# A change to a kernel

A Trainium2 kernel in Tile. Each change is traced through the code before it is run; then its result is given, and at the end why.

## The inputs

From the reference program:

~~~python
D_MODEL = 1024
BATCH = 1
SEQ = 1024
DEPTH = 1
EPS = 1e-6
POOL_WINDOWS = (2, 4, 8, 16)
N_POOL_GROUPS = len(POOL_WINDOWS)
POOL_WIDTH = D_MODEL // 2
POOL_GC = POOL_WIDTH // N_POOL_GROUPS
HEAD_DIM = 64
N_Q_HEADS = (D_MODEL // 2) // HEAD_DIM
N_KV_HEADS = 2
GROUP = N_Q_HEADS // N_KV_HEADS
ATTN_WIDTH = N_Q_HEADS * HEAD_DIM
KV_WIDTH = N_KV_HEADS * HEAD_DIM
WINDOW = 128
BLOCK = 128
NEG_INF = -1e30
ROPE_THETA = 500000.0
ROT_DIM = HEAD_DIM // 4
N_BRANCHES = 2
GATE_WIDTH = N_BRANCHES * D_MODEL
IN_SPLITS = (POOL_WIDTH, POOL_WIDTH + ATTN_WIDTH, POOL_WIDTH + ATTN_WIDTH + KV_WIDTH,
             POOL_WIDTH + ATTN_WIDTH + 2 * KV_WIDTH)
IN_WIDTH = POOL_WIDTH + ATTN_WIDTH + 2 * KV_WIDTH + GATE_WIDTH
D_FF = 4 * D_MODEL
kernel_name = "hybrid_pool_swa_sink_gated_block"
_drawn_inputs = setup_inputs
def setup_inputs(seed: int = 0) -> dict:
    key = jax.random.key(seed)
    ks = jax.random.split(key, 16)
    nrm = jax.random.normal
    f32 = jnp.float32
    def gain(k):
        return 1.0 + 0.1 * nrm(k, (DEPTH, D_MODEL), f32)
    return {
        "x": nrm(ks[0], (BATCH, SEQ, D_MODEL), f32),
        "g_mix_pre": gain(ks[1]),
        "w_in": nrm(ks[2], (DEPTH, D_MODEL, IN_WIDTH), f32) * D_MODEL ** -0.5,
        "b_in": 0.02 * nrm(ks[3], (DEPTH, IN_WIDTH), f32),
        "w_pool": nrm(ks[4], (DEPTH, N_POOL_GROUPS, POOL_GC, POOL_GC), f32) * POOL_GC ** -0.5,
        "pool_scale": 1.0 + 0.1 * nrm(ks[5], (DEPTH, POOL_WIDTH), f32),
        "attn_sinks": 0.5 * nrm(ks[6], (DEPTH, N_Q_HEADS), f32),
        "w_branch_pool": nrm(ks[7], (DEPTH, POOL_WIDTH, D_MODEL), f32) * POOL_WIDTH ** -0.5,
        "w_branch_attn": nrm(ks[8], (DEPTH, ATTN_WIDTH, D_MODEL), f32) * ATTN_WIDTH ** -0.5,
        "w_out": nrm(ks[9], (DEPTH, D_MODEL, D_MODEL), f32) * D_MODEL ** -0.5,
        "g_mix_post": gain(ks[10]),
        "g_mlp_pre": gain(ks[11]),
        "w_up": nrm(ks[12], (DEPTH, D_MODEL, D_FF), f32) * D_MODEL ** -0.5,
        "w_down": nrm(ks[13], (DEPTH, D_FF, D_MODEL), f32) * D_FF ** -0.5,
        "g_mlp_post": gain(ks[14]),
    }
def setup_inputs(seed=0):
    import zlib
    import numpy as np
    out = dict(_drawn_inputs(seed))
    spreads = {}
    factors = {'b_in': 3.3, 'attn_sinks': 8.0}
    for name, (base, spread) in spreads.items():
        noise = np.random.default_rng([zlib.crc32(name.encode()), seed]).standard_normal(out[name].shape)
        drawn = base * np.exp(spread * noise) if base else spread * noise
        out[name] = __import__('jax').numpy.asarray(drawn.astype(out[name].dtype))
    for name, factor in factors.items():
        out[name] = (out[name] * factor).astype(out[name].dtype)
    return out
~~~

## The kernel

This version passes the check below. Parts that the changes do not touch are left out, as marked.

~~~python
import numpy as np
from contextlib import ExitStack, nullcontext
import concourse.bass as bass
import concourse.tile as tile
from concourse import mybir
from concourse._compat import with_exitstack
F32 = mybir.dt.float32
F32R = mybir.dt.float32r
AF = mybir.ActivationFunctionType
ALU = mybir.AluOpType
AX = mybir.AxisListType
P = 128
S = 1024
D = 1024
NT = S // P
# ... lines 16 to 19 left out
NH = 8
# ... lines 21 to 27 left out
C_ID = 0
C_MASK = C_ID + P
C_CNT = C_MASK + 2 * P
C_N = C_CNT + 16
V_G = 0
V_BU = V_G + 8
V_BG = V_BU + 4
# ... lines 35 to 41 stand in the diff
    nc = tc.nc
    act, dve, pool, pe = nc.scalar, nc.vector, nc.gpsimd, nc.tensor
    cp = ctx.enter_context(tc.tile_pool(name="cp", bufs=1))
    bcp = ctx.enter_context(tc.tile_pool(name="bcp", bufs=2))
    st = ctx.enter_context(tc.tile_pool(name="st", bufs=3))
    wp = ctx.enter_context(tc.tile_pool(name="wp", bufs=6))
    sp = ctx.enter_context(tc.tile_pool(name="sp", bufs=3))
    psa_pool = tc.tile_pool(name="psa", bufs=1, space=bass.MemoryType.PSUM)
    psum = {"pool": psa_pool.__enter__(), "bufs": {"sc": 2, "mm": 4}}
    z_dram, y_dram, u_dram, s_dram = (spill[i:j] for i, j in ((0, 16), (16, 20), (20, 24), (24, 28)))
    cnt = [0]
    def nm(s):
        cnt[0] += 1
        return f"{s}_{cnt[0]}"
    def stage(shape):
        return st.tile([P] + shape, F32, tag="st", name=nm("st"))
# ... lines 58 to 61 left out
    ga_ = ctx.enter_context(tc.tile_pool(name="ga", bufs=6))
    ap_pool = tc.tile_pool(name="ap", bufs=1)
    ap_ = ap_pool.__enter__()
    def at(tag, bufs, shape, dt=F32):
        return ap_.tile([P] + shape, dt, tag=tag, name=nm(tag), bufs=bufs)
    def bank(tag, shape=None):
        return psum["pool"].tile([P] + (shape or [512]), F32, tag=tag, name=nm(tag), bufs=psum["bufs"][tag])
    def small(n=8, tag="sm"):
        return sp.tile([P, n], F32, tag=tag, name=nm(tag))
# ... lines 71 to 74 left out
    def split(hi, lo, src, eng=dve, first=None):
        if first is None:
            act.copy(hi, src)
# ... lines 78 to 80 left out
    def rsqrt(out_r, sums, n):
        s = small()
        act.activation(s[:, :n], sums, AF.Sqrt, scale=1.0 / D, bias=eps)
        ms = small()
        dve.tensor_scalar(ms[:, :n], sums, 1.0 / D, EPS, ALU.mult, ALU.add)
        r = small()
        dve.reciprocal(r[:, :n], s[:, :n])
        t = small()
        if n == 1:
            dve.scalar_tensor_tensor(t[:, :1], r[:, :1], r[:, :1], ms[:, :1], ALU.mult, ALU.mult)
        else:
            dve.tensor_tensor(t[:, :n], r[:, :n], r[:, :n], ALU.mult)
            dve.tensor_tensor(t[:, :n], t[:, :n], ms[:, :n], ALU.mult)
        dve.tensor_scalar(t[:, :n], t[:, :n], -0.5, 1.5, ALU.mult, ALU.add)
        dve.tensor_tensor(out_r, r[:, :n], t[:, :n], ALU.mult)
    ROOT_D = D ** -0.5
    def rsqrt_sum(out_r, a, b, n=1):
        s = small()
        ms = small()
        if n == 1:
            act.activation(s[:, :1], a, AF.Sqrt, bias=b)
            dve.tensor_tensor(ms[:, :1], a, b, ALU.add)
        else:
            dve.tensor_tensor(ms[:, :n], a, b, ALU.add)
            act.activation(s[:, :n], ms[:, :n], AF.Sqrt)
        r = small()
        dve.reciprocal(r[:, :n], s[:, :n])
        t = small()
        if n == 1:
            dve.scalar_tensor_tensor(t[:, :1], r[:, :1], r[:, :1], ms[:, :1], ALU.mult, ALU.mult)
        else:
            dve.tensor_tensor(t[:, :n], r[:, :n], r[:, :n], ALU.mult)
            dve.tensor_tensor(t[:, :n], t[:, :n], ms[:, :n], ALU.mult)
        dve.tensor_scalar(t[:, :n], t[:, :n], -0.5, 1.5, ALU.mult, ALU.add)
        dve.tensor_tensor(out_r, r[:, :n], t[:, :n], ALU.mult)
    cst = cp.tile([P, C_N], F32, name="cst")
    vec = cp.tile([P, V_N], F32, name="vec")
    snk = cp.tile([P, NH], F32, name="snk")
    nsnk = cp.tile([P, NH], F32, name="nsnk")
    r1 = cp.tile([P, NT], F32, name="r1")
# ... lines 121 to 127 left out
    warm = small(1, "warm")
    act.activation(warm, eps, AF.Identity)
    ident = cst[:, C_ID:C_ID + P]
    from_prev = cst[:, C_MASK:C_MASK + P].bitcast(mybir.dt.uint32)
    own_t = cst[:, C_MASK + P:C_MASK + 2 * P]
    neg = pad[:, :1]
    def bcast(src, n):
        t = bcp.tile([P, 1024], F32, tag="bc", name=nm("bc"))
        nc.sync.dma_start(t[:, :n], src.unsqueeze(0).broadcast_to([P, n]))
# ... lines 137 to 143 left out
    def mm_in(f, th, k, a=0, b=512):
        for j, (wh, xh) in enumerate(PASSES):
            pe.matmul(b_in[f, th][:, a:b], w_in_of(f, k, wh), xs_[k][th][:, xh, a:b],
                      start=k == 0 and j == 0 and a == 0, stop=k == NK - 1 and j == 2)
    b_in = {}
    for f in (0, 2):
        t = bank("sc", [2, 512])
        b_in[f, 0], b_in[f + 1, 0] = t[:, 0, :], t[:, 1, :]
    bz = bank("mm")
    for f in (4, 5):
        b_in[f, 0] = bank("mm")
    for j in range(9):
        pe.matmul(bz, zeros[:, :P], zeros, start=j == 0, stop=j == 8)
    def scaled(k, th, xs, a=0, b=512):
        t, gk = xs_[k][th], vec[:, V_G + k:V_G + k + 1]
        act.activation(t[:, 0, a:b], xs[:, a:b], AF.Identity, scale=gk)
        dve.scalar_tensor_tensor(t[:, 1, a:b], xs[:, a:b], gk, f32(t[:, 0, a:b]), ALU.mult, ALU.subtract)
    ssq = sp.tile([P, NT], F32, name="ssq", bufs=1)
    def square_row(n, t):
        nc.sync.dma_start(t, x[n])
# ... lines 164 to 176 stand in the diff
        nc.sync.dma_start(tables[th][:NR], rot[th])
    with tc.manual_schedule(engines={mybir.EngineType.PE}):
        for k in range(NK):
            if k % 2 == 0:
                xs = at("s4", 4, [S])
                wkv.append(ga_.tile([P, 2, 2, 256], F32R, tag="ga", name=nm("wkv")))
            xk = xs[:, k % 2 * 512:(k % 2 + 1) * 512]
            ws = stage([768]) if k else ws_first
            if k == 0:
                nc.sync.dma_start(vec, vecs)
# ... lines 187 to 192 left out
            xs_.append([xp.tile([P, 2, 512], F32R, tag="x", name=nm("x")) for _ in range(2)])
            q = wslot([2, 512]) if k < 6 else ga_.tile([P, 2, 512], F32R, tag="ga", name=nm("wq"))
            kv = wkv[-1]
            wq.append(q)
# ... lines 197 to 204 left out
            if k == 0:
                for a in (0, 256):
                    for f in range(4):
                        mm_in(f, 0, k, a, a + 256)
            elif k < 6:
                for f in range(4):
                    mm_in(f, 0, k)
# ... lines 212 to 223 stand in the diff
                xs = flat(yy.tile([P, 2, 512], F32, tag="y", name=nm("xs")))
# ... lines 225 to 232 stand in the diff
        a, b = pre[h] = stage([2, 2, 256]), stage([2, 2, 256])
        for t, c in ((a, 0), (b, 2)):
            for i in range(2):
                nc.sync.dma_start(t[:, i].rearrange("p m (k n) -> p m k n", n=P),
                                  w_ba[4 * h + i:4 * h + i + 3:2, :, c:c + 2, :].rearrange("m p k n -> p m k n"))
    def presum(h):
        (a11, a21), (a12, a22) = ([flat(t[:, i]) for i in range(2)] for t in pre[h])
        if h in summed:
            dve.tensor_tensor(a11, a22, a11, ALU.subtract)
            dve.tensor_tensor(a12, a12, a11, ALU.subtract)
            presum_store(h)
        else:
            dve.tensor_tensor(a22, a21, a22, ALU.add)
            dve.tensor_tensor(a21, a11, a21, ALU.subtract)
            summed.add(h)
# ... lines 248 to 251 left out
            nc.sync.dma_start(s_dram[2 * h:2 * h + 2, :, 256 * j:256 * j + 256].rearrange("m p c -> p m c"), t)
    presum_load(0)
    khi = at("khi", 1, [S], F32R)
    klo = at("klo", 1, [S], F32R)
# ... lines 256 to 261 stand in the diff
        elif f == 0:
            raw_q[th] = [yy.tile([P, 2, 512], F32, tag="y", name=nm("q")) if th else at("qkv", 3, [2, 512])]
        elif f == 2:
            raw_q[th].append(at("qkv", 3, [2, 512]))
    def raw_of(f, th):
# ... lines 267 to 275 stand in the diff
        turned[th] = [at("s4", 4, [2, 512])[:NR] for _ in range(2)]
        for i, o in enumerate(turned[th]):
            eng.tensor_tensor(o, t, tab[:NR, i, :].unsqueeze(1).broadcast_to([NR, 2, 512]), ALU.mult)
# ... lines 279 to 283 left out
    def rows_in(q, th, dst, m):
        for i, a, b, to in MOVES:
            q.dma_start(dst[to:to + b - a], raw_r[th][16 * m + a:16 * m + b, i, :])
    def keys_rest(q, th):
        t = raw_k[th] = at("s4", 4, [2, 512])[:, 0, :]
# ... lines 289 to 295 stand in the diff
    def split_v(src, tag, bufs):
        t = at(tag, bufs, [6, HD], F32R)
        pool.memset(f32(t[:, ::5, :]), 0.0)
        split(t[:, 1::3, :], t[:, 2:4, :], src, pool, pool)
        return flat(t)
    def split_q(n):
        qt = qts[n] = at("qt", 2, [2, 512], F32R)
        for i, src in enumerate(raw_q[n // 4]):
            hi, lo = (qt[:, h, i * 256:(i + 1) * 256].rearrange("p (m k) -> p m k", k=P) for h in range(2))
            split(hi, lo, src[:, :, n % 4 * P:(n % 4 + 1) * P])
    def post_v(n):
        b = bank("mm")
        t = tv[:, n * P:(n + 1) * P]
        pe.transpose(b[:, :P], t, ident)
        act.copy(t, b[:, :P])
        vf, old = (tv[:, i * P:(i + 1) * P].rearrange("p (h d) -> p h d", d=HD) for i in (n, max(n - 1, 0)))
        vs[n] = split_v(vf, "v", 4)
        if n:
            dv = at("df", 1, [2, HD])
            pool.tensor_tensor(dv, vf, old, ALU.subtract)
            dvs[n] = split_v(dv, "dv", 3)
    scores = {}
    SCALE = HD ** -0.5
    def wide(ap):
        return ap.unsqueeze(1).unsqueeze(1).broadcast_to([P, 2, 2, P])
# ... lines 321 to 323 left out
    def score(n, g):
# ... lines 325 to 327 left out
        if g == 0:
            scores[n] = at("s8", 3, [2, 4, P])
        s4 = scores[n][:, :, 2 * g:2 * g + 2, :]
        sb = bank("sc", [2, 2, 256])
        for i in range(2):
            m = 2 * g + i
            for j, (qx, kx) in enumerate(((0, klo), (1, khi), (0, khi))):
                for kv in range(2):
                    r = slice(kv * HD, (kv + 1) * HD)
                    pe.matmul(sb[:, kv, i, :nk], qt[r, qx, m * P:(m + 1) * P], kx[r, k0:k0 + nk],
                              start=j == 0, stop=j == 2)
        act.copy(s4, sb[:, :, :, nk - P:nk])
        prev[n, g] = s4, sb[:, :, :, :P] if n else wide(neg)
    prev, soft = {}, {}
    def score_prev(n, g):
        s4, other = prev.pop((n, g))
        dve.copy_predicated(s4, wide(from_prev), other)
    def softmax_max(n):
        s8 = scores[n].rearrange("p a b k -> p (a b) k")
        nmx, es, den = (sp.tile([P, NH], F32, tag=t, name=nm(t)) for t in ("nmx", "es", "den"))
        dve.tensor_reduce(nmx, s8, AX.X, ALU.max)
        dve.scalar_tensor_tensor(nmx, nmx, -SCALE, nsnk, ALU.mult, ALU.min)
        dve.tensor_tensor(es, snk, nmx, ALU.add)
        soft[n] = s8, nmx, es, den
    def softmax_exp(n, heads):
        s8, nmx, es, den = soft[n]
        if heads[0] == 0:
            act.activation(es, es, AF.Exp)
        for h in heads:
            act.activation(s8[:, h], s8[:, h], AF.Exp, scale=SCALE, bias=nmx[:, h:h + 1], accum_out=den[:, h:h + 1])
    def softmax_scale(n):
        s8, nmx, es, den = soft.pop(n)
        dve.tensor_tensor(den, den, es, ALU.add)
        dve.reciprocal(den, den)
        dve.tensor_tensor(s8, s8, den.unsqueeze(2).broadcast_to([P, NH, P]), ALU.mult)
    probs = {}
    def attend_t(n):
        s8 = scores.pop(n)
        pt = [at("s4", 4, [NH, P], F32R) for _ in range(2)]
        bs = bank("sc", [2, 4, P])
        for kv in range(2):
            for m in range(4):
                pe.transpose(bs[:, kv, m], s8[:, kv, m], ident)
        split(*(flat(t) for t in pt), bs.rearrange("p a b k -> p (a b k)"))
        probs[n] = pt, None
    def attend_own(n):
        if n:
            pt = probs[n][0]
            pc = [at("s4", 4, [NH, P], F32R) for _ in range(2)]
            for t, s in zip(pc, pt):
                dve.tensor_tensor(t, f32(s), own_t.unsqueeze(1).broadcast_to([P, NH, P]), ALU.mult)
            probs[n] = pt, pc
    WINDOW = ((HD, 0), (3 * HD, 4 * HD))
    def attend_v(n):
# ... lines 382 to 390 left out
        act.copy(flat(yt), flat(yb))
# ... lines 392 to 418 left out
    class Pairs:
# ... lines 420 to 472 left out
        def mm(self, b, p, i, kts=range(4), after=False):
# ... lines 474 to 479 left out
        def m1(self, p, b, f=None, chain=None):
# ... lines 481 to 483 left out
            if chain is None:
                act.copy(self.f0[p][:, 512:], b)
            else:
                self.start(p, chain, b)
        def start(self, p, b, src=None):
            act.copy(b, self.f0[p][:, 512:] if src is None else src)
            self.chain[p] = b
        def m6(self, p):
            b = self.chain[p]
            self.mm(b, p, 6, after=True)
            act.copy(self.f0[p][:, 512:], b)
# ... lines 495 to 497 left out
        def m7(self, p, f1):
            b = self.chain[p]
            self.mm(b, p, 7, after=True)
            self.copied = act.copy(f1[:, 512:], b)
# ... lines 502 to 551 left out
    def half(p, i):
        if i == 1:
            gt.f0[p] = ga_.tile([P, S], F32, tag="ga", name=nm("f0"))
        f, b = gt.f0[p], bank("mm")
        for kt in range(4):
            gt.mm(b, p, i, (kt,))
            if kt == 1:
                for th in range(2):
                    if hurry[0]:
                        due[th].append(lambda th=th: flush(between[th]))
# ... lines 562 to 564 left out
        act.copy(f[:, 512:] if i == 1 else f[:, :512], b)
        if i == 2:
            nc.sync.dma_start(f_spill(p), gt.f0.pop(p))
    def load_wb(gi):
        ws = stage([D])
        nc.sync.dma_start(ws, w_bp[gi])
        sc = vec[:, V_PS + gi:V_PS + gi + 1]
        def high():
            wb[gi] = wslot([D]), wslot([D])
            act.activation(wb[gi][0], ws, AF.Identity, scale=sc)
# ... lines 575 to 577 left out
    def wb_mm(gi):
        whi, wlo = wb[gi]
        t = ga_.tile([P, D], F32, tag="ga", name=nm("wt"))
        bs = [bank("mm") for _ in range(2)]
        for dj, b in enumerate(bs):
            if dj:
                yield 3 * 0.227
            for j, (ph, w) in enumerate(((0, whi), (1, whi), (0, wlo))):
                pe.matmul(b, wpts[0][:, ph, gi, :], w[:, dj * 512:(dj + 1) * 512], start=j == 0, stop=j == 2)
        for dj, b in enumerate(bs):
            act.copy(t[:, dj * 512:(dj + 1) * 512], b)
# ... lines 589 to 592 left out
    def f_spill(p):
        return u_dram[2 * p - 16] if p > 7 else z_dram[2 * p]
    def others():
        for f in (4, 5, 0, 1, 2, 3):
            b_in[f, 1] = bank("mm")
            for k in range(NK):
                mm_in(f, 1, k)
# ... lines 600 to 602 left out
                if k == NK - 1:
                    close_in(f, 1)
                    if f == 5:
                        keys_rest(nc.sync, 1)
                        turn(1, pool)
                        turn_end(1, pool)
# ... lines 609 to 615 stand in the diff
            if f == 2:
                gt.load(2 * spilled[0])
                between[0].append(lambda: gt.operand(spilled[0], 1))
# ... lines 619 to 624 stand in the diff
            between[0].append(lambda j=j: gt.operand(*steps[j + 3]))
            if i == 1:
                gt.load(2 * steps[j + 4][0])
            gi = 3 - j // 4
# ... lines 629 to 636 left out
    def fill(t):
        owed[0] += t
        while owed[0] > 0:
            c = next(stream, None)
            if c is None:
                owed[0] = 0.0
                return
            owed[0] -= c
    chains = {}
    def chain_start(gi):
        f = chains[gi][0]
        act.activation(f, f, AF.Identity, bias=vec[:, V_BU + gi:V_BU + gi + 1])
        chains[gi] = f, 1
    def chain_steps(gis):
        for gi in gis:
            f, step = chains[gi]
            w = WINDOWS[gi]
            if gi % 2 == 0:
                t = g32([S])
            elif 2 * step < w:
                t = ga_.tile([P, S], F32, tag="ga", name=nm("t"))
            elif gi == 1:
                t = tv
            else:
                t = gate_result()
            dve.tensor_tensor(t[:, step:], f[:, step:], f[:, :S - step], ALU.add)
            dve.tensor_copy(t[:, :step], f[:, :step])
            if step == 1:
                chain_u.append((gi, f))
            chains[gi] = t, 2 * step
    chain_u = []
    def chain_neg():
        if chain_u:
            gi, f = chain_u.pop(0)
            act.activation(f, f, AF.Identity, scale=-1.0 * WINDOWS[gi])
            nc.scalar.dma_start(u_dram[gi], f)
    pool_raw = {}
    def pool_diff(gi):
        w, (t, step) = WINDOWS[gi], chains.pop(gi)
        dve.scalar_tensor_tensor(t[:, :w - 1], t[:, :w - 1], 1.0 * w, cst[:, C_CNT:C_CNT + w - 1], ALU.mult, ALU.mult)
        nc.gpsimd.dma_start(t, u_dram[gi], accum_op=ALU.add)
        pool_raw[gi] = t
    def pool_split(gi, tile_):
        hi, lo = ysp[gi] = [flat(tile_([2, 512])) for _ in range(2)]
        t, r = pool_raw.pop(gi), 1.0 / WINDOWS[gi]
        act.activation(hi, t, AF.Identity, scale=r)
        dve.scalar_tensor_tensor(lo, t, r, f32(hi), ALU.mult, ALU.subtract)
    def gate_first(f, b):
        act.copy(f, b)
    def gate_close(m, f):
        gate_finish(m, f)
    def gate_finish(m, f):
        dve.tensor_tensor(f, f, rb, ALU.mult)
# ... lines 690 to 693 left out
    def gate_sigmoid(m, f):
        act.activation(f, f, AF.Sigmoid, bias=vec[:, V_BG + m:V_BG + m + 1])
        if m not in (14, 15):
            nc.scalar.dma_start(z_dram[m], f)
    def gate_close_third(m, f, b):
        act.copy(f[:, :512], b)
# ... lines 700 to 705 left out
    def load_x(kt, place):
        for k in (kt, 4 + kt):
            t = place()
            nc.sync.dma_start(t, xt[k])
            raw_x.setdefault(kt, []).append(t)
    def scale_gate(kt):
        a = raw_x[kt][0]
        act.activation(a, a, AF.Identity, scale=vec[:, V_G + kt:V_G + kt + 1])
    def sum_gate(kt):
        gb = vec[:, V_G + 4 + kt:V_G + 5 + kt]
# ... lines 716 to 724 left out
            for i, n in enumerate(names):
                gt.X[n][kt] = hi[:, i, :], lo[:, i, :]
    for kt in range(4):
        for n, (k, th) in (("B11", (kt, 0)), ("B21", (4 + kt, 0)), ("B22", (4 + kt, 1))):
# ... lines 729 to 767 stand in the diff
        softmax_exp(0, range(3))
        fill(2.5)
        score_all(1)
        softmax_exp(0, range(3, 8))
        score_prev(1, 0)
        score_prev(1, 1)
        fill(0.7)
        softmax_scale(0)
        post_v(1)
# ... lines 777 to 779 left out
        wpts.append(wpt)
        fill(3.7)
        for n in range(NT):
            attend_t(n)
            attend_own(n)
            if n == 0:
                presum(1)
            flush(due[0])
            if n + 1 < NT:
                early = 1.0 if n > 2 else 0.0
                softmax_exp(n + 1, range(4))
                fill(early)
                softmax_exp(n + 1, range(4, 8))
# ... lines 793 to 804 stand in the diff
            if n == 6:
                scale_gate(0)
                sum_gate(0)
# ... lines 808 to 812 left out
            hurry[0] = n < NT - 3
            fill(1.2 if n < NT - 1 else 0.0)
            hurry[0] = False
            if n + 2 < NT:
                score_all(n + 2)
                if n == 0:
                    presum(1)
# ... lines 820 to 823 left out
            flush(due[1])
            fill({5: 2.0, 6: 2.6, 7: 0.0}.get(n, 0.6))
            if n + 2 < NT:
                post_v(n + 2)
            if n == 4:
                load_x(0, lambda: at("qkv", 3, [S]))
            if n == 5:
                gt.load(16, at("qkv", 3, [NK, P]))
            if n == 6:
                gt.load(17, yy.tile([P, NK, P], F32, tag="y", name="r17"))
            if n + 2 < NT:
                softmax_max(n + 2)
            if n:
# ... lines 837 to 839 left out
        fill(1e3)
# ... lines 841 to 845 left out
        attend_sum(NT - 1)
# ... lines 847 to 857 left out
    def g_place():
        return g32([S])
    def load_f0(p):
        f = gt.f0[p] = ga_.tile([P, S], F32, tag="ga", name=nm("f0")) if 1 <= p <= 7 else g32([S])
# ... lines 862 to 866 left out
    def load_pair_of(p):
        gt.load(2 * p)
        gt.load(2 * p + 1, xp.tile([P, NK, P], F32, tag="x", name=nm("r1")) if p < 6 and p % 2 == 0 else g32([NK, P]))
    with tc.manual_schedule(engines={mybir.EngineType.PE, mybir.EngineType.DVE, mybir.EngineType.Activation,
# ... lines 871 to 873 left out
        gt.m1(6, bank("mm"), ga_.tile([P, S], F32, tag="ga", name=nm("f0")))
        gt.split37(8, wslot)
        gt.split56(8, wslot)
        gt.m1(7, bank("mm"), ga_.tile([P, S], F32, tag="ga", name=nm("f0")))
# ... lines 878 to 888 left out
        held = g32([2, 512])
        b3 = {p: bank("at") for p in (8, 9)}
        gt.mm(b3[8], 8, 3)
        act.copy(held[:, 0, :], b3[8])
        gt.operand(9, 4)
        gt.mm(b3[9], 9, 3)
        act.copy(held[:, 1, :], b3[9])
# ... lines 896 to 898 left out
        act.activation(warm, r1[:, :1], AF.Sigmoid)
# ... lines 900 to 938 left out
    def attn_hi(name, o, tile_):
        attn[name] = hi, _ = tile_([2, 512]), tile_([2, 512])
        act.copy(flat(hi), flat(attn_raw[o]))
# ... lines 942 to 949 left out
    def attn_diff(o, other):
        t = attn_raw[o]
        act.activation(flat(t), flat(t), AF.Identity, scale=-1.0)
# ... lines 953 to 964 left out
    V, U = slice(512, 1024), slice(0, 512)
    with tc.manual_schedule(engines=MANUAL):
# ... lines 967 to 971 left out
        gt.mm(gt.chain[0], 0, 6, after=True)
        act.copy(gt.f0[0][:, V], gt.chain[0])
# ... lines 974 to 978 left out
        gt.mm(gt.chain[0], 0, 7, after=True)
        gt.split37(1, wslot)
        for p in range(1, 7):
# ... lines 982 to 991 left out
            act.copy(f1[:, V], b)
# ... lines 993 to 998 left out
            act.copy(gt.f0[p][:, V], c)
# ... lines 1000 to 1005 left out
            act.copy(f1[:, U], b)
            dve.tensor_tensor(f1, f1, rb, ALU.mult)
# ... lines 1008 to 1014 left out
            dve.tensor_tensor(f0, f0, rb, ALU.mult)
# ... lines 1016 to 1028 left out
    def gate_load(m):
        t = g32([S])
        nc.sync.dma_start(t, z_dram[m])
# ... lines 1032 to 1052 left out
    def ba_sums_hi(p):
        hi = wslot([NK, P])
        act.copy(flat(hi), flat(ba_sums[p]))
# ... lines 1056 to 1061 left out
    def ba_mm(b, p, i, after=False):
# ... lines 1063 to 1067 left out
    def ba_m1(p):
        ba_first[p], ba_chain[p] = bank("at"), bank("mm")
        ba_mm(ba_first[p], p, 1)
        act.copy(ba_chain[p], ba_first[p])
    def ba_m2(p):
        b, z = ba_first.pop(p), ba_z[p][0]
        ba_mm(b, p, 2, after=True)
        dve.tensor_tensor(z[:, U], z[:, U], b, ALU.mult)
    def ba_m6(p):
        ba_f[p] = ga_.tile([P, S], F32, tag="ga", name=nm("fv"))
        ba_mm(ba_chain[p], p, 6, after=True)
        act.copy(ba_f[p][:, U], ba_chain[p])
# ... lines 1080 to 1082 left out
    def ba_m7(p):
        f, z = ba_f[p][:, V], ba_z[p][1]
        ba_mm(ba_chain[p], p, 7, after=True)
        act.copy(f, ba_chain[p])
# ... lines 1087 to 1090 left out
        ba_mm(b, p, 4, after=True)
# ... lines 1092 to 1094 left out
        ba_mm(b, p, 3, after=True)
        dve.tensor_tensor(f, f, b, ALU.add)
        dve.tensor_tensor(z[:, V], z[:, V], f, ALU.mult)
    with tc.manual_schedule(engines=MANUAL):
        c, e, f0 = gt.chain.pop(6), gt.fifth.pop(6), gt.f0.pop(6)
        f1, g0, g1 = gate_result(), gt.f0.pop(7), g32([S])
# ... lines 1101 to 1106 left out
        act.copy(f1[:, V], c)
        dve.tensor_tensor(f1[:, V], f1[:, V], e, ALU.add)
        gt.operand(7, 4)
        gt.mm(c, 6, 4, after=True)
# ... lines 1111 to 1113 left out
        gt.mm(e, 6, 3, after=True)
# ... lines 1115 to 1129 left out
        gt.mm(b7, 7, 4, after=True)
# ... lines 1131 to 1137 left out
        gt.mm(b5, 7, 3, after=True)
# ... lines 1139 to 1190 left out
        act.activation(dst, src, AF.Identity, scale=-1.0)
# ... lines 1192 to 1195 left out
    def merged(m):
        zp = zm[m]
        first, second = zp[:, :512], zp[:, 512:]
        if m < 4:
            if m % 2 == 0:
                s3raw.append(ga_.tile([P, 2, 512], F32, tag="ga", name=nm("s3")))
# ... lines 1202 to 1243 left out
        for th in range(2):
# ... lines 1245 to 1287 left out
    junk_b = bcp.tile([P, D], F32, tag="bc", name="junk_b")
# ... lines 1289 to 1302 left out
    def wo_mm(bs, a, w, after=False):
# ... lines 1304 to 1313 left out
    def out_sq(n, h):
        act.activation(junk_b[:, :512], ct[n][:, h * 512:(h + 1) * 512], AF.Square, scale=ROOT_D,
                       accum_out=osq[:, h, n:n + 1])
    def root(ns):
        ms = ort[:, 1, ns]
        dve.scalar_tensor_tensor(ms, osq[:, 0, ns], EPS, osq[:, 1, ns], ALU.add, ALU.add)
        act.activation(ort[:, 0, ns], ms, AF.Sqrt)
    def invert(ns):
        s, ms, r, t = (ort[:, i, ns] for i in range(4))
# ... lines 1323 to 1363 left out
        act.activation(t3, b12, AF.Identity, scale=g1)
# ... lines 1365 to 1384 left out
    def up_close0(m, f):
        act.activation(f[:, 512:], f[:, 512:], AF.Relu)
        act.activation(f, f, AF.Square)
        def store():
# ... lines 1389 to 1392 left out
            s4 = (g32([S]) if m < 2 * NF0 else bcp.tile([P, S], F32, tag="bc", name=nm("s4")))
# ... lines 1394 to 1570 left out
    B_OF = {"B11": (0, 0), "B12": (0, 1), "B21": (1, 0), "B22": (1, 1)}
# ... lines 1572 to 1577 left out
    def w_block(name, s_):
        h, dj = B_OF[name]
        return w_rows[s_, h][:, :, dj * 512:(dj + 1) * 512]
    def m1_late(p):
        up.m1(p, bank("mm"), bcp.tile([P, S], F32, tag="bc", name=nm("f0")) if p < 6 else None)
# ... lines 1583 to 1645 left out
    up.rest(0, ga_.tile([P, S], F32, tag="ga", name="f1_first"), b6, b7, bank("at"), done=(6, 7),
            b4=bank("mm"))
    for p in range(1, NP):
# ... lines 1649 to 1682 left out
        if last:
            up.rest(p, g32([S]), b6, bank("mm"), bank("at"), done=(6,))
# ... lines 1685 to 1689 left out
        up.m7(p, g32([S]))
# ... lines 1691 to 1694 left out
    gfin_b = bcast(g_mlp_post, D)
# ... lines 1696 to 1702 left out
    def acc4(name):
        return [dl.tile([P, 512], F32, tag="acc", name=nm(name), bufs=4) for _ in range(4)]
# ... lines 1705 to 1708 left out
    sq = sp.tile([P, 2, NT], F32, tag="fsq", name="fsq", bufs=1)
    rr = sp.tile([P, NT], F32, tag="frr", name="frr", bufs=1)
    junk = dl.tile([P, 512], F32, tag="junk", name="junk", bufs=1)
    res, xf = {}, {}
    def held(name, dt=F32):
# ... lines 1714 to 1722 left out
    def operands(i, s_):
        r = (s_ + NS // 2) % NS if i == 7 else s_
        if i == 3 or i == 7 and s_ < NS // 2:
            if s_ == 0:
                fo = [h[:, k] for h in (dl.tile([P, 2, 2, 512], F32R, tag="c12", name=nm("c12f"), bufs=1),)
                      for k in range(2)] if i == 3 else [held("hold", F32R) for _ in range(2)]
# ... lines 1729 to 1749 left out
        if i == PRODUCTS[-1] and s_ >= NS - 2:
            fo, wo_ = ([held("hold", F32R) for _ in range(2)] for _ in range(2))
# ... lines 1752 to 1778 left out
    def quarters(i, s_, ft, wt):
# ... lines 1780 to 1782 left out
        f2, w2 = [wslot([3, 256]) for _ in range(2)], [ar([4, 256]) for _ in range(2)]
        split(*f2, fs)
        split(*w2, tt)
        f1, w1 = [wslot([4, 256]) for _ in range(2)], [ar([4, 256]) for _ in range(2)]
        split(*f1, halved(ft))
        for k in (slice(2, 4), slice(0, 1)):
# ... lines 1789 to 1796 left out
    def quarters_mm(i, s_):
# ... lines 1798 to 1800 left out
        if s_ == 0:
            order = (5, 6, 1, 7, 3, 2, 4) if i == 5 else (5, 6, 1, 3, 7, 2, 4)
            mine, other = ("mm", "at") if i == 5 else ("at", "mm")
            for q in order:
                part[q] = bank(other if q in ONTO else mine, [2, 256])
                if q in onto:
                    act.copy(part[q], block_of(u4, *ONTO[q]))
# ... lines 1808 to 1814 left out
    def quarters_close(i):
# ... lines 1816 to 1818 left out
        act.copy(a, part[1])
# ... lines 1820 to 1831 left out
    def down_mm(i, s_, bs, after, order, last=(NS - 1, 1)):
# ... lines 1833 to 1836 left out
                          start=not after and s2 == 0 and k2 == 0 and j == 0,
                          stop=(s2, k2) == last[:2] and j == 2, skip_group_check=after)
    def fin_sq(n, dj, v):
# ... lines 1840 to 1845 stand in the diff
    squared = []
    def read_x1(n, t):
        nc.sync.dma_start(flat(t), x1_dram[n])
        with tc.issue_after(squared[-1].ins):
            act.activation(flat(t), flat(t), AF.Identity, scale=ort[:, 4, n:n + 1])
# ... lines 1851 to 1853 left out
    def scaled_eps():
        q = ort[:, 5, :]
        dve.reciprocal(ort[:, 4, :], r1)
        dve.tensor_tensor(q, r1, r1, ALU.mult)
        dve.scalar_tensor_tensor(q, q, EPS, nsq, ALU.mult, ALU.add)
        dve.scalar_tensor_tensor(ort[:, 6, :], q, EPS, q, ALU.mult, ALU.mult)
    def add_eps(ns, dj):
        dve.tensor_tensor(sq[:, dj, ns], sq[:, dj, ns], ort[:, 6, ns], ALU.add)
    def fin_out(n, hv):
        if n not in xf:
            read_x1(n, stage([2, 512]))
        for dj in (1, 0):
            o = xf[n][:, dj, :]
            dve.scalar_tensor_tensor(o, hv[dj][n % 4], rr[:, n:n + 1], o, ALU.mult, ALU.add)
            (nc.scalar if dj and n == NT - 1 else nc.sync).dma_start(out[n][:, dj * 512:(dj + 1) * 512], o)
    def last_tile(i, n, b, order):
        t = n - 4
        sums = small(2, "sq")
        b2 = bank("at", [256])
        for h, o in ((0, b[:, :256]), (1, b2)):
            c = slice(h * 256, (h + 1) * 256)
            for s2, k2, _ in order:
# ... lines 1876 to 1882 left out
                dve.tensor_tensor(u[t][:, c], u[t][:, c], b2, ALU.add)
            act.activation(junk[:, c], u[t][:, c], AF.Square, scale=ROOT_D, accum_out=sums[:, h:h + 1])
        e = small()[:, :1]
# ... lines 1886 to 1892 stand in the diff
        dve.scalar_tensor_tensor(t2, t2, 3.0, r, ALU.subtract, ALU.mult)
        xo = flat(xf[n])
        for q, a, b_, h in ((nc.scalar, 512, 1024, v[t]), (nc.sync, 0, 256, c11[t][:, :256]),
                            (nc.scalar, 256, 512, c11[t][:, 256:])):
# ... lines 1897 to 1906 left out
    c11, c12 = acc4("c11"), []
    AHEAD = 2
    def after_sixth(t):
# ... lines 1910 to 1912 left out
        if t == 3:
            add_eps(slice(0, 4), 1)
            rsqrt_sum(rr[:, 0:4], sq[:, 0, 0:4], sq[:, 1, 0:4], 4)
    def after_seventh(t, b):
# ... lines 1917 to 1929 stand in the diff
    def loads(j):
        for name, first, n in LOADS:
            if 0 <= j - first < n:
                later(name, j - first)
    SUMS = {j: [] for j in range(NS * len(PRODUCTS))}
    for s_ in range(NS):
        SUMS[8 + s_].append((first_sum, s_))
    for s_ in range(NS):
        SUMS[min(9 + s_, 15)].append((quarter_sums, s_))
        SUMS[(17, 18, 20, 21, 23, 24, 25, 26)[s_]].append((second_sum, s_))
        SUMS[(25, 26, 34, 36, 22, 22, 23, 24)[s_]].append((third_sum, s_))
        SUMS[43 + s_].append((last_sum, s_))
    for s_ in range(NS):
        SUMS[27 + s_ // 2].append((quarter_sums, s_))
# ... lines 1944 to 1946 left out
    def ends(j):
        if 40 <= j < 44:
            fin_half(j - 40, 0, c11[j - 40])
# ... lines 1950 to 1953 left out
        if j in OUT_AT:
            fin_out(OUT_AT.index(j), (c11, c12))
# ... lines 1956 to 1967 left out
    def down_step(j, i, s_):
# ... lines 1969 to 2004 left out
        for t in range(4):
            if i == 1:
                act.copy(u[t], bs[t])
            elif i == 2:
                act.copy(c11[t], bs[t])
            elif i == 4:
# ... lines 2011 to 2014 left out
                    with tc.manual_schedule(engines=CORE):
                        last_tile(i, n, bs[t], late[-2:])
                    continue
# ... lines 2018 to 2025 stand in the diff
            operands(*steps[j])
        for j, step in enumerate(steps[:-1]):
            down_step(j, *step)
    down_step(len(steps) - 1, *steps[-1])
    rpool.__exit__(None, None, None)
def _layout(inputs):
# ... lines 2032 to 2034 left out
    w_in, b_in = a["w_in"][0], a["b_in"][0]
    def tiles(w):
# ... lines 2037 to 2039 left out
        for g, (i, j) in enumerate(((slice(0, h), slice(h, ROT)), (slice(h, ROT), slice(0, h)))):
            ts.append(np.concatenate([p for m in range(4) for p in (q[:, m, i], q[:, 4 + m, j])]
# ... lines 2042 to 2047 left out
    consts = np.zeros((P, C_N), f)
    consts[:, C_ID:C_ID + P] = np.eye(P, dtype=f)
    consts[:, C_MASK:C_MASK + P] = np.triu(np.ones((P, P), f), 1)
    consts[:, C_MASK + P:C_MASK + 2 * P] = np.triu(np.ones((P, P), f))
    inv = f(THETA) ** (-np.arange(0, ROT, 2, dtype=f) / f(ROT))
    ang = np.arange(S, dtype=f)[:, None] * inv[None, :].astype(f)
# ... lines 2054 to 2056 left out
    consts[:, C_CNT:C_CNT + 16] = (f(1.0) / np.arange(1, 17, dtype=f))[None, :]
    vecs = np.concatenate([
        a["g_mix_pre"][0].reshape(8, P).T,
        b_in[:512].reshape(4, P).T,
        b_in[1280:].reshape(16, P).T,
# ... lines 2062 to 2067 stand in the diff
        ("x", x.reshape(NT, P, D)),
        ("consts", consts),
        ("vecs", c(vecs)),
        ("sinks", c(a["attn_sinks"][0])),
# ... lines 2072 to 2085 left out
def kernel(**inputs):
# ... lines 2087 to 2090 left out
    for name, arr in _layout(inputs):
        arrays[f"in_{name}_dram"] = np.ascontiguousarray(arr)
        args.append(nc.dram_tensor(f"in_{name}_dram", arr.shape, F32, kind="ExternalInput").ap())
    x1 = nc.dram_tensor("x1_dram", (NT, P, D), F32, kind="Internal").ap()
    spill = nc.dram_tensor("spill_dram", (28, P, S), F32, kind="Internal").ap()
    wbp = nc.dram_tensor("wbp_dram", (8, P, 4, P), F32, kind="Internal").ap()
    fd = nc.dram_tensor("f_dram", (NF // 2, P, 9, 512), F32, kind="Internal").ap()
    out = nc.dram_tensor("out_0_dram", (NT, P, D), F32, kind="ExternalOutput").ap()
# ... lines 2099 to 2101 left out
    return r.results[0]["out_0_dram"].reshape(1, S, D)
~~~

## The check

Each version is built for the chip and then run in the instruction-level simulator with its race detector on. The run must end, and the outputs must be finite and agree with the reference within bounds. A version can fail by a data race, a semaphore race, a deadlock, NaN or inf, wrong values, a read of memory that it has not written, or a refusal by the build. The simulator fills memory that was never written with NaN and refuses most reads of bytes that still belong to an earlier tile. Tile gives a tile its slot at its first write; tiles of one tag take their slots in the order in which the code first writes them, while other ready work may be reordered; a deadlock over slots is found when the kernel is built.

## Change 1, to the kernel above

~~~diff
--- before.py
+++ after.py
@@ -35,7 +35,8 @@
 V_PS = V_BG + 16
 V_ONE = V_PS + 4
 V_BQ = V_ONE + 1
-V_N = V_BQ + 6
+V_BV = V_BQ + 6
+V_N = V_BV + 1
 @with_exitstack
 def block_kernel(ctx: ExitStack, tc, xt, x, consts, vecs, sinks, rot, g_post, g_mlp, g_mlp_post,
                  w_qkv, w_u, w_g, w_pool, w_bp, w_ba, w_o, w_up, w_dn, x1_dram, spill, wbp_dram, f_dram, out):
@@ -164,13 +165,18 @@
         act.activation(t, t, AF.Square, accum_out=ssq[:, n:n + 1])
     rb = bcp.tile([P, 1024], F32, tag="bc", name="rb_all")
     tv = bcp.tile([P, 1024], F32, tag="bc", name="tv")
+    def factors(th):
+        n = slice(4 * th, 4 * th + 4)
+        rsqrt(r1[:, n], ssq[:, n], 4)
+        t = rows_of[th] = at("s4", 4, [2, 512])[:, 0, :]
+        dve.tensor_copy(t.rearrange("p (n k) -> p n k", k=P), r1[:, n].unsqueeze(2).broadcast_to([P, 4, P]))
     def make_rb(th):
-        c, n = slice(th * 512, (th + 1) * 512), slice(4 * th, 4 * th + 4)
-        rsqrt(r1[:, n], ssq[:, n], 4)
-        row = z_dram[0][0][c]
-        nc.gpsimd.dma_start(row.rearrange("(n p) -> p n", p=P), r1[:, n])
-        nc.gpsimd.dma_start(rb[:, c], row.unsqueeze(0).broadcast_to([P, 512]))
+        b, t = bank("mm"), rows_of.pop(th)
+        for n in range(4):
+            pe.transpose(b[:, n * P:(n + 1) * P], t[:, n * P:(n + 1) * P], ident)
+        act.copy(rb[:, th * 512:(th + 1) * 512], b)
     NR = 80
+    squares_late, rows_of = {}, {}
     tables = {}
     def load_table(th):
         tables[th] = at("s4", 4, [2, 512])
@@ -212,12 +218,12 @@
             if k < 6:
                 for f in (4, 5):
                     mm_in(f, 0, k)
-        for f in (4, 5, 0, 1, 2, 3):
+        for f in (4, 5, 0, 1):
             for k in (6, 7):
                 mm_in(f, 0, k)
+        nc.sync.dma_start(cst, consts)
         for n in range(4):
             square_row(n, at("qkv", 3, [S]) if n < 3 else at("s4", 4, [S]))
-        make_rb(0)
         load_table(0)
         for k in range(NK):
             if k % 2 == 0:
@@ -225,8 +231,8 @@
             nc.sync.dma_start(xs[:, k % 2 * 512:(k % 2 + 1) * 512], xt[k][:, 512:])
             scaled(k, 1, xs[:, k % 2 * 512:(k % 2 + 1) * 512])
         for n in range(4, NT):
-            square_row(n, at("s8", 3, [2, 4, P]).rearrange("p a b k -> p (a b k)") if n < 7 else at("s4", 4, [S]))
-    nc.sync.dma_start(cst, consts)
+            squares_late[n] = at("s8", 3, [2, 4, P]).rearrange("p a b k -> p (a b k)") if n < 7 else at("s4", 4, [S])
+            nc.sync.dma_start(squares_late[n], x[n])
     nc.sync.dma_start(snk, sinks.unsqueeze(0).broadcast_to([P, NH]))
     pre = {}
     def presum_load(h):
@@ -256,6 +262,7 @@
     vs, dvs = {}, {}
     qts = {}
     raw_r, raw_q = {}, {}
+    unbiased = {}
     def raw_in(f, th):
         if f == 4:
             raw_r[th] = at("qkv", 3, [2, 512])
@@ -267,9 +274,13 @@
         return raw_r[th][:, f - 4, :] if f > 3 else raw_q[th][f // 2][:, f % 2, :]
     def close_in(f, th):
         raw_in(f, th)
-        t = raw_of(f, th)
+        t = o = raw_of(f, th)
+        if f < 4 and not th:
+            if f % 2 == 0:
+                unbiased[f // 2] = at("s8", 3, [2, 4, P]).rearrange("p a b k -> p a (b k)")
+            t = unbiased[f // 2][:, f % 2]
         dve.tensor_tensor(t, b_in.pop((f, th)), rb[:, th * 512:(th + 1) * 512], ALU.mult)
-        act.activation(t, t, AF.Identity, bias=vec[:, V_BQ + f:V_BQ + f + 1])
+        act.activation(o, t, AF.Identity, bias=vec[:, V_BQ + f:V_BQ + f + 1])
     turned, raw_k = {}, {}
     def turn(th, eng):
         t, tab = raw_r[th][:NR], tables.pop(th)
@@ -289,7 +300,8 @@
         q.dma_start(t[:48], raw_r[th][NR:, 0, :])
         q.dma_start(t[NR:], raw_r[th][NR:, 1, :])
     def values_out(q, th, m):
-        q.dma_start(tv[32 * m:32 * m + 32, th * 512:(th + 1) * 512], raw_of(m, th)[48:80])
+        q.dma_start(tv[32 * m:32 * m + 32, th * 512:(th + 1) * 512],
+                    raw_of(m, th)[48:80] if th else unbiased[m // 2][48:80, m % 2])
     def split_k(th):
         c = slice(th * 512, (th + 1) * 512)
         split(khi[:, c], klo[:, c], raw_k.pop(th))
@@ -609,7 +621,8 @@
                         rows_in(nc.sync, 1, raw_k[1], 4)
                     elif f < 4:
                         values_out(nc.sync, 1, f)
-                        rows_in(nc.sync, 1, raw_of(f, 1), f)
+                    if f in (1, 2, 3):
+                        rows_in(nc.sync, 1, raw_of(f - 1, 1), f - 1)
                     if f == 1:
                         split_k(1)
                 yield 3 * 0.227
@@ -619,6 +632,8 @@
         gt.load(2 * spilled[1])
         steps = [(p, i) for p in spilled + (6, 7) for i in (1, 2)]
         for j, (p, i) in enumerate(steps[:16]):
+            if j == 1:
+                rows_in(nc.sync, 1, raw_of(3, 1), 3)
             if j == 0:
                 between[0].append(lambda: gt.operand(*steps[1]))
                 between[0].append(lambda: gt.operand(*steps[2]))
@@ -729,39 +744,45 @@
             gt.X[n][kt] = xs_[k][th]
     LOW, HIGH = range(4), range(4, 8)
     with tc.manual_schedule(engines={mybir.EngineType.PE, mybir.EngineType.DVE, mybir.EngineType.Activation}):
+        factors(0)
+        make_rb(0)
+        for f in (2, 3):
+            for k in (6, 7):
+                mm_in(f, 0, k)
+        for n in range(4, NT):
+            act.activation(squares_late[n], squares_late[n], AF.Square, accum_out=ssq[:, n:n + 1])
         close_in(4, 0)
         close_in(5, 0)
         turn(0, dve)
         keys_rest(nc.sync, 0)
-        load_table(1)
-        for m in (0, 1):
-            close_in(m, 0)
-            values_out(nc.scalar, 0, m)
-        make_rb(1)
-        dve.tensor_scalar(nsnk, snk, -1.0, None, ALU.mult)
         turn_end(0, dve)
         rows_in(nc.sync, 0, raw_k[0], 4)
-        for m in (2, 3):
+        for m in range(4):
             close_in(m, 0)
-            values_out(nc.scalar, 0, m)
-        for m in (0, 1):
-            rows_in(nc.sync, 0, raw_of(m, 0), m)
-        for m in (2, 3):
-            rows_in(nc.scalar, 0, raw_of(m, 0), m)
+            rows_in((nc.sync, nc.scalar, nc.scalar, nc.gpsimd)[m], 0, raw_of(m, 0), m)
+        for m in range(4):
+            values_out(nc.gpsimd, 0, m)
+        load_table(1)
+        factors(1)
+        fill(4.0)
+        make_rb(1)
         act.activation(warm, r1[:, :1], AF.Exp)
-        fill(5.4)
+        fill(1.4)
+        presum(0)
+        presum(0)
+        dve.tensor_scalar(nsnk, snk, -1.0, None, ALU.mult)
         split_k(0)
+        fill(6.5)
         split_q(0)
-        fill(3.4)
+        fill(1.6)
         score_all(0)
-        presum(0)
+        act.activation(tv[:, :512], tv[:, :512], AF.Identity, bias=vec[:, V_BV:V_BV + 1])
         score_prev(0, 0)
         score_prev(0, 1)
         softmax_max(0)
-        post_v(0)
         split_q(1)
         fill(2.2)
-        presum(0)
+        post_v(0)
         wps = stage([4, P])
         nc.sync.dma_start(wps, w_pool)
         presum_load(1)
@@ -793,12 +814,12 @@
                 softmax_scale(n + 1)
                 if n != 2:
                     flush(lazy)
-                if n + 2 < NT:
-                    split_q(n + 2)
                 fill((5.0 if n == 1 else 4.4) - early)
                 hurry[0] = True
                 fill(1.4)
                 hurry[0] = False
+                if n + 2 < NT:
+                    split_q(n + 2)
             else:
                 fill(4.0)
                 split_gate(0, lambda: xp.tile([P, 2, 512], F32R, tag="x", name=nm("T")))
@@ -1840,6 +1861,15 @@
         squared.append(act.activation(junk, v, AF.Square, scale=ROOT_D, accum_out=sq[:, dj, n:n + 1]))
     def fin_gain(dj, o, v):
         dve.tensor_tensor(o, v, gfin_b[:, dj * 512:(dj + 1) * 512], ALU.mult)
+    def half_gain(dj, o, v):
+        dve.scalar_tensor_tensor(o, v, -0.5, gfin_b[:, dj * 512:(dj + 1) * 512], ALU.mult, ALU.mult)
+    def rsqrt_late(out_r, a, b):
+        s, ms, r, t = (small()[:, :1] for _ in range(4))
+        act.activation(s, a, AF.Sqrt, bias=b)
+        dve.tensor_tensor(ms, a, b, ALU.add)
+        dve.reciprocal(r, s)
+        dve.scalar_tensor_tensor(t, r, r, ms, ALU.mult, ALU.mult)
+        dve.scalar_tensor_tensor(out_r, t, 3.0, r, ALU.subtract, ALU.mult)
     def fin_half(n, dj, v):
         fin_sq(n, dj, v)
         fin_gain(dj, v, v)
@@ -1886,7 +1916,7 @@
         dve.tensor_tensor(e, sq[:, 1, n:n + 1], sums[:, 0:1], ALU.add)
         s, ms, r, t2 = (small()[:, :1] for _ in range(4))
         act.activation(s, sums[:, 1:2], AF.Sqrt, bias=e)
-        dve.scalar_tensor_tensor(c11[t], u[t], -0.5, gfin_b[:, :512], ALU.mult, ALU.mult)
+        half_gain(0, c11[t], u[t])
         dve.tensor_tensor(ms, sums[:, 1:2], e, ALU.add)
         dve.reciprocal(r, s)
         dve.scalar_tensor_tensor(t2, r, r, ms, ALU.mult, ALU.mult)
@@ -1917,13 +1947,11 @@
         dve.tensor_tensor(v[t], v[t], b, ALU.add)
         dve.tensor_tensor(u[t], u[t], b, ALU.add)
         fin_sq(4 + t, 1, v[t])
+        half_gain(1, v[t], v[t])
         if t == 3:
-            dve.scalar_tensor_tensor(v[t], v[t], -0.5, gfin_b[:, 512:], ALU.mult, ALU.mult)
             add_eps(slice(4, NT), 1)
             for n in range(4, NT):
                 load_x1(n)
-        else:
-            fin_gain(1, v[t], v[t])
     TAGS = {1: ("at",) * 4, 3: ("at", "mm", "mm", "mm"), 7: ("mm", "at", "at", "at"), 4: ("at", "mm", "mm", "mm")}
     banks = {}
     LOADS = (("B11", 4, 3), ("B12", 5, 8), ("B22", 13, 8), ("B21", 41, 8))
@@ -2018,8 +2046,8 @@
                 down_mm(i, s_, bs, False, late)
                 dve.tensor_tensor(u[t], u[t], bs[t], ALU.add)
                 fin_sq(n, 0, u[t])
-                fin_gain(0, c11[t], u[t])
-                rsqrt_sum(rr[:, n:n + 1], sq[:, 0, n:n + 1], sq[:, 1, n:n + 1])
+                half_gain(0, c11[t], u[t])
+                rsqrt_late(rr[:, n:n + 1], sq[:, 0, n:n + 1], sq[:, 1, n:n + 1])
                 fin_out(n, (c11, v))
     with tc.manual_schedule(engines={mybir.EngineType.DVE}):
         for j in range(1, AHEAD):
@@ -2062,6 +2090,7 @@
         a["pool_scale"][0].reshape(4, P).T,
         np.ones((P, 1), f),
         tiles(b_in[None, 512:1280]).reshape(6, P).T,
+        b_in[1152:1280, None],
     ], axis=1)
     return [
         ("xt", c(x.T).reshape(NK, P, S)),
~~~

### Trace

1. The diff, hunk by hunk:
- `V_BV`: one more column in `vec`, with a matching column in `vecs`.
- `factors`/`make_rb`: the DRAM round trip becomes four PE transposes into a `mm` bank, fed by an `s4` tile.
- First loop: f 2 and 3 lose k 6, 7; `cst` loads earlier; squares 4..7 only load, into `s8`/`s4`.
- `unbiased`: `close_in` for th 0, f<4 goes through `s8` tiles, which `values_out` reads.
- `others`: `rows_in` runs one f later, and m=3 runs at `j == 1`.
- Prologue: reordered, with new `fill` amounts and a bias on `tv[:, :512]`.
- Token loop: `split_q(n + 2)` moves after two fills.
- Tail: `half_gain` for tokens 4..7 and `rsqrt_late` for tokens 4..6.

2. `vec`. V_BV = V_BQ + 6 and the appended array has one column. The splits 512, 1024, 1152, 1280 make `b_in[1152:1280]` the V bias. `values_out` fills tv rows 32m..32m+31, and `post_v` reads those rows as h·64+d, so natural order is expected. The body of `tiles` is partly left out. Nothing printed contradicts the order.

3. `make_rb`. `t[p, n*128+k] = r1[p, n]`, so each transpose gives `b[k, n*128+p] = r1[p, n]`, which is the token order of `rb`. In `mm`, four slots hold bz, b_in 4, b_in 5 and this bank. The transposes do not accumulate into each other's columns. The late `mm_in` of f 2, 3 goes to the `sc` banks, still open. `ident` comes from `cst`, whose DMA is traced earlier.

4. Does the fill reach `close_in(4, 1)` before `make_rb(1)` writes `rb[:, 512:]`? Each k costs 3·0.227 = 0.681. `fill(4.0)` runs six pieces (5·0.681 = 3.405 < 4.0, 6·0.681 = 4.086), so k 0..5. k=7 comes in `fill(1.4)`, after `make_rb(1)`. That order holds.

5. `s8`, three slots: squares 4, 5, 6, then unbiased 0 and 1, then scores[0]. The squares precede the closes on Activation. scores[1] takes an unbiased slot once the `values_out` DMAs finish. `s4`, four slots: table 0, square 7, rows 0, two turned, raw_k 0. Rows 0 and square 7 end before turned and raw_k need slots, so at most four are live. `turned[1]` and raw_k 1 come after `split_k(0)`.

6. Tail. `rsqrt_late` yields (t−3)·r, minus twice the refined root; `half_gain` gives −0.5·gain·value. The product has the right sign and size. All of v[0..3] and c11 for tokens 4..6 now use the half form, while tokens 0..3 keep `rsqrt_sum` with `fin_gain`. Four `sm` tiles on three slots work because `s` is last read by the reciprocal, before t's first write.

7. `qkv`, three slots. After the early squares the users are raw_r[0], raw_q[0][0], raw_q[0][1], then raw_r[1] at the close of f=4, th 1, then `raw_q[th].append(at("qkv", 3, [2, 512]))` at the close of f=2, th 1. raw_q[1][0] is a `yy` tile. raw_r[0] ends with the `rows_in` and keys DMAs of th 0, so raw_r[1] gets its slot. Which slot can f=2's tile take?
- raw_q[0] is read by `split_q(0)` to `split_q(3)` (`raw_q[n // 4]`), so both of its slots are held until `split_q(3)`.
- raw_r[1] is read by `rows_in(..., 1, ..., 2)` and by m=3, both after f=2 closes.

Hence f=2 of th 1 may be closed only after `split_q(3)` in the DVE order.

8. Old order, counted in fill time. Prologue: 5.4+3.4+2.2+2.5+0.7+3.7 = 17.9. Iteration n=0 adds 4.4+1.4+1.2+0.6 = 7.6, giving 25.5. At n=1 `split_q(3)` stands before `fill(5.0)`, thus at 25.5. The f=2 close is piece 40, after 39·0.681 = 26.6 has been spent, so it came after `split_q(3)`. `split_q(4)` at n=2 stood at 25.5+8.2 = 33.7. It needs f=3 closed (piece 48, begun at 32.0). Both old constraints agree with the printed costs.

9. New order. Prologue: 4.0+1.4+6.5+1.6+2.2+2.5+0.7+3.7 = 22.6. At n=0, `fill(4.4)` raises the total to 27.0, past 26.6, so piece 40 runs inside it and traces `close_in(2, 1)`. At that point not even `split_q(2)` has been traced. `split_q(3)` stands at 22.6+7.6+6.4 = 36.6.

10. Could left-out lines shift this? Call hidden fill H, and let hidden yields delay the stream. The old kernel needed f=3's piece begun before 33.7+H, since `split_q(4)` reads its result. f=2 is eight pieces, at least 5.4, earlier, so before 28.3+H. The new `split_q(3)` is at 36.6+H. For hidden lines unchanged by the diff, the close still precedes it by about 8.

11. Can the order bend? This section is `manual_schedule` for PE, DVE and Activation. `close_in(2, 1)` first writes the new tile with `dve.tensor_tensor(t, b_in.pop((f, th)), ...)`. The residual part of `split_q(3)` uses the default `eng=dve` and lies later in that queue. The DVE write awaits a slot held by raw_q[0]; raw_q[0] awaits the later DVE reads. raw_r[1] cannot help: the `rows_in` for m=2 writes into the very tile that has no slot, and m=3 writes f=3's half of that same tile. The cycle closes.

12. Rope rows of m=3 at `j == 1`: others ends at 32.7 plus one `half`, before the new `split_q(4)` near 44.2. This would be in time.

13. Weighing: the numerical changes and the new transposes hold up. The larger prologue fills together with the later `split_q` put the f=2 close ahead of the last readers of both raw_q[0] tiles, on every schedule. The forecast is a slot deadlock over tag `qkv`, found when the kernel is built.

Verdict before the run: it deadlocks (chance of passing: 12 in 100).

### Result

The version deadlocked.

~~~text
DeadlockException: Deadlock detected!
Tile v_196_1270 (needed by I-1271, InstMemset from kernel.py::310) is waiting for a slot of tag 'v' of pool 'ap' (bufs=4); all of that tag's slots are held by v_102_691, v_111_762, v_132_935, v_163_1105.
Tile dv_198_1276 (needed by I-1277, InstMemset from kernel.py::310) is waiting for a slot of tag 'dv' of pool 'ap' (bufs=3); all of that tag's slots are held by dv_113_768, dv_134_941, dv_165_1111.
Tile bc_611_3797 (needed by I-3798, InstDMACopy from kernel.py::137) is waiting for a slot of tag 'bc' of pool 'bcp' (bufs=2); all of that tag's slots are held by rb_all_113, tv_114.
Tile st_143_995 (needed by I-996, InstDMACopy from kernel.py::441) is waiting for a slot of tag 'st' of pool 'st' (bufs=3); all of that tag's slots are held by st_104_697, st_105_698, st_122_860.
Tile qkv_121_853 (needed by I-854, InstTensorTensor from kernel.py::282) is waiting for a slot of tag 'qkv' of pool 'ap' (bufs=3); all of that tag's slots are held by qkv_74_483, qkv_76_495, qkv_86_558.
If the tiles on a line above must be live at the same time, raise bufs= for their tag or give some of them another tag.
  line 2128, in kernel: with tile.TileContext(nc) as tc:
~~~

## Trying a fix

Steps 7, 9 and 11 found it: waiting `qkv_121_853` is f=2 of th 1, `InstTensorTensor` I-854; `qkv_74_483` and `qkv_76_495` are `raw_q[0]`, `qkv_86_558` is `raw_r[1]`. Both remaining th 0 splits must precede `fill(4.4)`; restoring the old line alone leaves `split_q(3)` at 30.2.

~~~diff
--- before.py
+++ after.py
@@ -815,9 +815,12 @@
                 if n != 2:
                     flush(lazy)
+                if n == 0:
+                    split_q(2)
+                    split_q(3)
                 fill((5.0 if n == 1 else 4.4) - early)
                 hurry[0] = True
                 fill(1.4)
                 hurry[0] = False
-                if n + 2 < NT:
+                if 1 < n < NT - 2:
                     split_q(n + 2)
             else:
~~~

At 22.6, before piece 40, the last reads of both `raw_q[0]` tiles are now queued, so f=2 gets a slot. The two `qt` slots suffice, since `score_all(0)` and `score_all(1)` come earlier; tiles 4 to 7 keep the late split. The stream still runs 4.7 further ahead after the prologue, so a hidden wait on `st` or a left-out operand remains the main risk. Chance of passing: 77 in 100.

The patched version passed the check.

The pass confirms that queuing both splits ahead of the n=0 fill cures the deadlock; the patched version was not run on a chip. "must precede `fill(4.4)`" is too strong: what this order needs is only that both splits come before piece 40 in that fill, or the new tile could have a slot elsewhere. Given up is the late split for tiles 2 and 3; tile 3's split now stands one iteration earlier than in the first kernel. No `st` fault appeared.

## Why change 1 failed

A tile's first write needs a slot whose remaining users do not wait for that write, whether by the order of an engine, as with `raw_q[0]`, or through the new tile itself, as with `raw_r[1]`. `manual_schedule` fixes the DVE order, so the close of f=2 for th 1 had to follow the last th 0 split.

What protected these lines before was an order that no line states: the old fills came to 25.5 when `split_q(3)` was queued, and the close began only after 26.6. The change spent that margin twice, by larger prologue fills and by the later split.

On a chip. The build stops while the instructions are being ordered, so no program exists and nothing reaches a chip.

The trace in hindsight. The forecast was right. Step 7 found the three holders, and steps 9 and 11 closed the cycle. The recounts hold: 17.9, 22.6, 26.6, 27.0, 33.7 and 36.6. Steps 8 to 10 rest on left-out lines, since further `fill` calls or yields could stand there; step 10 bounded that with H, but it uses one H for two points of the loop: a left-out `fill` late in n=1 would count for the old `split_q(4)` and not for the new `split_q(3)`. Step 11 relies on the unprinted tail of `split` for its DVE part. The result settles the doubt that hidden lines might shift the close behind `split_q(3)`. The failing build could not test the numerical claims of steps 2, 3 and 6; the patched version keeps those lines and passed within the check's bounds.

To carry over. When filler work from a generator is given more time or a reader is moved behind it, recount at which fill each generator piece first writes a pooled tile, and check that some slot it can take has no remaining user that must wait for that write, as a reader later on the same manually ordered engine must.
